# A change to a kernel

A Trainium2 kernel in raw Bass. Each change is traced through the code before it is run; then its result is given, and at the end why.

## The inputs

From the reference program:

~~~python
D_MODEL = 2048
BATCH = 1
SEQ = 256
DEPTH = 2
CTX_LEN = 256
GRID_W = 64
Q_BLOCK = 128
ROPE_THETA = 10000.0
EPS = 1e-6
GQA_HEADS = 8
GQA_KV_HEADS = 2
GQA_GROUP = GQA_HEADS // GQA_KV_HEADS
GQA_HEAD_DIM = 128
GQA_WIDTH = GQA_HEADS * GQA_HEAD_DIM
MLA_HEADS = 8
MLA_NOPE_DIM = 128
MLA_ROPE_DIM = 64
MLA_QK_DIM = MLA_NOPE_DIM + MLA_ROPE_DIM
MLA_V_DIM = 128
MLA_Q_RANK = 512
MLA_KV_RANK = 512
MLA_WIDTH = MLA_HEADS * MLA_V_DIM
D_MIX = GQA_WIDTH + MLA_WIDTH
IN_SIZES = (GQA_WIDTH, GQA_KV_HEADS * GQA_HEAD_DIM, GQA_KV_HEADS * GQA_HEAD_DIM, GQA_WIDTH,
            MLA_Q_RANK, MLA_KV_RANK, MLA_ROPE_DIM, MLA_WIDTH)
D_IN = GQA_WIDTH + 2 * GQA_KV_HEADS * GQA_HEAD_DIM + GQA_WIDTH + MLA_Q_RANK + MLA_KV_RANK + MLA_ROPE_DIM + MLA_WIDTH
D_POOL = D_MODEL // 2
D_ATTN = D_MODEL // 2
D_MIX_2 = D_POOL + D_ATTN
POOL_WINDOWS = (2, 4, 8, 16)
N_POOL_GROUPS = len(POOL_WINDOWS)
POOL_GROUP = D_POOL // N_POOL_GROUPS
DIFF_HEAD_DIM = 64
ROPE_BASE = 10000.0
def setup_inputs(seed=0):
    out = dict(first_inputs(seed))
    for name, value in second_inputs(seed + 1).items():
        if name != "x":
            out[name + "_2"] = value
    return out
def setup_inputs(seed=0):
    import zlib
    import numpy as np
    out = dict(_drawn_inputs(seed))
    spreads = {}
    factors = {'ctx': 3.554,
     'b_ada': 8.0,
     'norm_g': 8.0,
     'q_gain': 8.0,
     'k_gain': 8.0,
     'cq_gain': 8.0,
     'ckv_gain': 8.0,
     'w_uq': 3.374,
     'norm_w_2': 3.827,
     'pool_scale_2': 5.988,
     'q_norm_w_2': 8.0,
     'k_norm_w_2': 8.0,
     'lambda_q1_2': 3.451,
     'lambda_k1_2': 8.0,
     'lambda_k2_2': 7.483,
     'subln_w_2': 35.187}
    for name, (base, spread) in spreads.items():
        noise = np.random.default_rng([zlib.crc32(name.encode()), seed]).standard_normal(out[name].shape)
        drawn = base * np.exp(spread * noise) if base else spread * noise
        out[name] = __import__('jax').numpy.asarray(drawn.astype(out[name].dtype))
    for name, factor in factors.items():
        out[name] = (out[name] * factor).astype(out[name].dtype)
    return out
~~~

## The kernel

This version passes the check below. Parts that the changes do not touch are left out, as marked.

~~~python
from contextlib import ExitStack
import numpy as np
import concourse.bass as bass
from concourse import mybir
P = 128
D = 2048
KC = D // P
S = 256
T = 2 * S
HEADS = 8
HD = 128
KV_HEADS = 2
GQA_GROUP = HEADS // KV_HEADS
RANK = 512
RC = RANK // P
LAYERS = 4
EPS = 1e-6
GRID_W = 64
WINDOWS = (2, 4, 8, 16)
PAD = 8
SLOT = 1024
RAW = 4
SPL = 2
KS = 4
GF = 256
ADA_UNIT = 2048
ADA_ROWS = 3 * D // P
ADA_BLOCKS = 3 * D // 512
# ... lines 29 to 37 stand in the diff
ADA_ORDER = (0, 4, 1, 5, 2, 6, 3, 7, 8, 9, 10, 11)
F32 = mybir.dt.float32
F32R = mybir.dt.float32r
ALU = mybir.AluOpType
ACT = mybir.ActivationFunctionType
AX = mybir.AxisListType
BY_QUARTER = tuple((j, s) for s in range(4) for j in range(2))
PAIRED = ((0, 0), (1, 0), (0, 1), (1, 1), (0, 2), (0, 3), (1, 2), (1, 3))
IN_TURN = tuple((j, s) for j in range(2) for s in range(4))
LAT = slice(S, T)
ALL = slice(0, T)
def lam_init(layer):
    return 0.8 - 0.6 * float(np.exp(-0.3 * layer))
def plan_phases():
    phases = []
    at = dict.fromkeys(("slot", "group", "fd", "fa", "tfull", "ada", "sq", "ms", "root", "apply", "head", "kroot",
                        "knorm", "att", "qk", "sub", "perm", "step", "xsq", "mod"), 0)
    def add(kind, **kw):
        ph = dict(kind=kind, at=dict(at), **kw)
        phases.append(ph)
        return ph
    def linear(name, layer, pairs, toks, mode, evac, dst, ada=0, sync=False, heads=None, att=None, sub=None,
               ahead=0, off=0, ranks=None, mod=""):
        add("linear", name=name, layer=layer, pairs=pairs, toks=toks, mode=mode, evac=evac, dst=dst, ada=ada,
            sync=sync, heads=heads or {}, att=att, sub=sub, ahead=ahead, off=off, ranks=ranks, mod=mod)
        at["mod"] += sum(map(int, mod))
        at["slot"] += 8 * pairs
        at["group"] += 2 * pairs
        at["ada"] += ada
        at["sq"] += sum(1 for h in range(2 * pairs) if squares(name, h))
        if evac in ("copy", "res"):
            at["fd"] += 2 * pairs
        else:
            at["fa"] += 2 * pairs
            at["tfull"] += 2 * pairs
        if evac == "res":
            at["xsq"] += 2 * pairs - 1
        if sub:
            at["sub"] += HEADS
    def attention(layer, comps, scale, slots, both, wide=False):
        spans = [(q0 + qt * P, nk) for q0, nk in ([(S, T), (0, S)] if both else [(S, T)]) for qt in range(S // P)]
        if wide:
            steps = [(2 * pair + e, q0, nk) for pair in range(HEADS // 2) for q0, nk in spans for e in range(2)]
        else:
            steps = [(h, q0, nk) for h in range(HEADS) for q0, nk in spans]
        a = dict(steps=steps, comps=comps, scale=scale, at0=at["att"], qk0=at["qk"], layer=layer, wide=wide)
        assert wide or len(steps) + 1 <= slots
        at["att"] += len(steps)
        at["qk"] += len(steps) * comps
        return a
    def all_stages(groups):
        return {4 * g + s: (kind, j, s) for g, (kind, j) in groups.items() for s in range(4)}
    add("start")
    add("opening")
    at["step"] += KC
    at["apply"] += KC
    at["ada"] += ADA_FIRST
    for layer in range(LAYERS):
        both = layer % 2 == 0
        toks = ALL if both else LAT
        if layer > 0:
            add("root", layer=layer)
            add("apply", layer=layer, name="ada")
            at["apply"] += KC
        q_heads = {7: ("q", 0, 0), 8: ("q", 1, 0), 9: ("q", 0, 1), 11: ("q", 1, 1), 12: ("q", 2, 0), 14: ("q", 2, 1)}
        if layer < 2:
            beside = 0 if layer == 0 else 1
            vec = (lambda m: m) if layer == 0 else (lambda m: "")
            linear("q", layer, 2, toks, "feat", "copy", "Q", heads=q_heads, ahead=5, ada=2 * beside,
                   mod=vec("0000000011111111"))
            linear("kv", layer, 1, ALL, "kv", "copy", "KV", ada=beside, mod=vec("11111210"), heads=all_stages({0: ("q", 3), 1: ("k", 0)}))
            att = attention(layer, 1, HD ** -0.5, 34, both)
            att["first"] = at["slot"]
            linear("cq", layer, 1, toks, "feat", "copy", "C", att=att, ada=beside, mod=vec("11111111"))
            linear("ckv", layer, 1, ALL, "feat", "copy", "C", att=att, off=2, ada=beside, mod=vec("11111111"))
            linear("g_mla", layer, 2, toks, "feat", "silu", "G", att=att, ada=2 * beside, mod=vec("0111111111111111"))
            add("kr", layer=layer, att=att, mod=vec("10"))
            at["mod"] += sum(map(int, vec("10")))
            at["slot"] += 2
            at["group"] += 1
            at["fd"] += 1
            linear("g_gqa", layer, 2, toks, "feat", "gate", "Q", sync=True, ranks="cq", ada=beside, mod=vec("1111121212111000"))
            def count_ranks():
                at["step"] += RC
                at["ms"] += RC
                at["root"] += 1
                at["apply"] += RC
            count_ranks()
            for name, groups, t, turn in (("cq", [("QN", g, "feat") for g in range(4)]
                                           + [("QR", g, "feat") for g in range(2)], toks, ()),
                                          ("ckv", [("KN", g, "feat") for g in range(4)]
                                           + [("VM", g, "tok") for g in range(4)], ALL,
                                           (("KR", 0), ("QR", 0), ("QR", 1), ("QR", 2), ("QR", 3)))):
                add("short", name=name, layer=layer, toks=t, evac=groups, turn=turn,
                    ranks="ckv" if name == "cq" else None)
                at["slot"] += len(groups)
                at["group"] += len(groups)
                at["fd"] += len(groups)
                at["perm"] += len(turn)
                if name == "cq":
# ... lines 138 to 146 stand in the diff
            att = attention(layer, 2, 64 ** -0.5, 34, both)
            att["first"] = at["slot"]
            linear("pool_v", layer, 2, toks, "feat", "copy", "Q", att=att, mod=vec("0101010101010101"))
            add("mix", layer=layer, att=att)
            at["slot"] += 2
# ... lines 152 to 161 stand in the diff
    assert at["mod"] == KC * len(MOD_BLOCKS), at["mod"]
    phases[-1]["end"] = dict(at)
    return phases
def squares(name, group):
    return name in ("q", "k") or (name == "kv" and group == 0)
def build(nc, dram, out):
    PH = plan_phases()
    SLOTS = PH[-1]["end"]["slot"]
    ctx = ExitStack()
    with ctx:
        cursor = [(nc.sbuf_base + 31) // 32 * 32]
        def place(name, shape, dt=F32, at=None):
            words = int(np.prod(shape[1:]))
            if at is None:
                at = cursor[0]
                cursor[0] += (words * 4 + 31) // 32 * 32
                assert cursor[0] <= nc.sbuf_usable_end, (name, cursor[0])
            return nc.alloc_sbuf_tensor_at(name, shape, dt, offset=at)
        h_base = cursor[0]
        hh = place("h_high", [P, KC, T], F32R)
        hl = place("h_low", [P, KC, T], F32R)
        kn = place("k_nope", [P, HEADS, T], at=h_base)
        vm = place("v_mla", [P, 4, HEADS * HD], at=h_base + 16384)
        qn = place("q_nope", [P, HEADS, T], at=h_base + 32768)
        qr = place("q_rope", [P, 4, T], at=h_base + 49152)
        x_base = cursor[0]
        xT = place("x_residual", [P, KC, T])
        craw = place("c_raw", [P, 2 * RC, T], at=x_base)
        c_low = place("c_low", [P, 2 * RC, T], F32R, at=x_base)
        kb = place("k_gqa", [P, KV_HEADS, T], at=x_base + 16384)
        vb = place("v_gqa", [P, 4, KV_HEADS * HD], at=x_base + 20480)
        cqh = place("c_q_high", [P, RC, T], F32R, at=x_base + 16384)
        krb = place("k_rope", [P, 1, T], at=x_base + 24576)
        k2 = place("k_diff", [P, HEADS, T], at=x_base)
        v2 = place("v_diff", [P, 4, HEADS * HD], at=x_base + 16384)
        Q = place("mix_a", [P, HEADS, T])
        G = place("mix_b", [P, HEADS, T])
        raw = place("w_raw", [P, RAW, SLOT])
        whi = place("w_high", [P, SPL, SLOT], F32R)
        wlo = place("w_low", [P, SPL, SLOT], F32R)
        ada_base = cursor[0]
        ada_w = place("ada_w", [P, 2, ADA_UNIT])
        ckh = place("c_kv_high", [P, RC, T], F32R, at=ada_base)
        tmp = place("tmp", [P, 6, T])
        mod_acc = ada_w[:, 0, :].rearrange("p (c f) -> p c f", c=2)
        mod_w = ada_w[:, 1, :].rearrange("p (b f) -> p b f", b=2)
        ada_row = tmp[:, 5, :]
        sc_in = place("cond", [P, KC, 4])
        sc32 = place("cond_silu", [P, KC, 32])
        adaT = place("ada", [P, LAYERS * ADA_ROWS, 4])
        adaB = place("ada_bias", [P, LAYERS * ADA_ROWS])
        mod_scale = place("mod_scale", [P, KC, 2])
        consts = place("consts", [P, 6, P])
        ONES, ONES64, IDENT = consts[:, 0, :], consts[:, 1, :], consts[:, 2, :]
        PERM_HEADS = (consts[:, 3, :], consts[:, 5, :])
        PERM_MLA = consts[:, 4, :]
        ropeA = place("rope_heads", [P, 2, S])
        ropeB = place("rope_mla", [P, 2, S])
        pool_v = place("pool_values", [P, 2, PAD + S + PAD])
        pool_s = place("pool_sums", [P, 2, PAD + S + PAD])
        pool_edge = place("pool_edge", [P, 4, 2, 2, PAD])
        cols = place("gain_cols", [P, N_COLS])
        sel = place("select", [P, 4])
        lam = place("lambda", [P, 8])
        stat = place("softmax_stats", [P, 8, 4])
        eps_col = place("eps", [P, 1])
        x_ms = place("x_mean_square", [P, 8])
        x_rs = place("x_root", [P, 8])
        q_ms = place("q_mean_square", [P, 64])
        q_rs = place("q_root", [P, 64])
        lamv = pool_s[:, :, :].rearrange("p b n -> p (b n)")[:, 0:512].rearrange("p (a b d) -> p a b d", a=4, b=2)
        M = ctx.enter_context(nc.psum_tensor("products", [P, 4, 512], F32))
        SC = ctx.enter_context(nc.psum_tensor("scores", [P, 2, 512], F32))
        B = ctx.enter_context(nc.psum_tensor("turned", [P, 512], F32))
        AD = ctx.enter_context(nc.psum_tensor("modulation", [P, 512], F32))
        def sem(name):
            return ctx.enter_context(nc.semaphore(name))
        raw_landed = [sem(f"raw_landed{i}") for i in range(RAW)]
        ada_landed = [sem(f"ada_landed{i}") for i in range(ADA_RING)]
        high_done, low_done = sem("high_done"), sem("low_done")
# ... lines 242 to 245 left out
        ada_used, ada_rowed = sem("ada_used"), sem("ada_rowed")
# ... lines 247 to 287 left out
        def columns_ready(layer, parts):
            if layer == 0 and parts == 2:
                return ada_ready, ADA_FIRST
            if (layer, parts - 1) in ADA_SPANS:
                return ada_ready, ADA_FIRST + ADA_SPANS.index((layer, parts - 1)) + 1
            return mod_ready, 2 * MOD_SPANS.index((layer, parts - 1)) + 2
# ... lines 294 to 297 left out
        for ph in PH:
            n = {"linear": 2 * ph.get("pairs", 0), "short": len(ph.get("evac", ())), "kr": 1, "mix": 4}.get(
                ph["kind"], 0)
            for g in range(n):
                if ph["kind"] == "linear" and ph["evac"] not in ("copy", "res"):
# ... lines 303 to 309 left out
        for ph in PH:
            FD_AT[ph["at"]["slot"]] = ph["at"]["fd"]
            if ph["kind"] == "linear" and ph["evac"] == "copy":
# ... lines 313 to 320 left out
        for ph in PH:
            if ph["kind"] != "linear":
                continue
            for k, (kind, j, st) in ph["heads"].items():
# ... lines 325 to 327 left out
        for e, layer in enumerate(sorted(v[0] for v in SWAPS.values())):
            SWAP_DMAS.append(SWAP_DMAS[-1] + (2 if layer < 2 else 8))
        PARTS, n_parts = [], 0
        for ph in PH:
# ... lines 332 to 354 left out
        def unit_place(u):
            if u < OPEN_UNITS:
                r = u % ADA_RING
                place = ada_w[:, r - 4, :] if r >= 4 else \
                    (Q, G)[r // 2][:, 4 * (r % 2):4 * (r % 2) + 4, :].rearrange("p t n -> p (t n)")
# ... lines 360 to 362 left out
        for ph in PH:
            if ph["kind"] not in ("linear", "kr"):
                continue
            if ph.get("ada"):
                BLOCKS_DONE[4 * ph["at"]["ada"]] = ph["at"]["mod"] // KC
            p = ph["at"]["mod"]
            for k, count in enumerate(map(int, ph["mod"])):
# ... lines 370 to 375 left out
        BLOCKS_BY_UNITS = {4 * q + 4: ph["at"]["mod"] // KC for ph in PH if ph.get("ada")
                           for q in range(ph["at"]["ada"], ph["at"]["ada"] + ph["ada"])}
        OUT_FIRST = {ph["at"]["mod"] // KC: ph["at"]["slot"] for ph in PH
                     if ph.get("name") == "out" and ph["layer"] == 0}
        def split_beside(pi, t, split):
            beside = {5: {3: 1, 5: 2, 7: 3, 10: 4, 13: 5}, 3: {3: 1, 7: 2, 11: 3}}[PH[pi + 1]["ahead"]]
            if t in beside:
                split(PH[pi + 1]["at"]["slot"] + beside[t])
        def slot_plan(ph, i):
            if opens(ph, i):
                return BY_QUARTER
            return PAIRED if ph["ahead"] and i == 0 else IN_TURN
# ... lines 388 to 397 left out
            s = slot - ph["att"]["first"]
            return s if s <= len(ph["att"]["steps"]) else None
        def scale_col(a, h, q0, e):
            return (h * 4 + q0 // P) * a["comps"] + e
        @block.sync
        def _(sp):
            ws, was = dram["w_slots"], dram["ada_slots"]
            def slot(n):
                if n >= RAW:
                    sp.wait_ge(slot_used, n - RAW + 1)
                sp.dma_start(raw[:, n % RAW, :], ws[n, :, :]).then_inc(raw_landed[n % RAW], 16)
                if n in SWAPS:
                    swap(*SWAPS[n])
                for p in PIECES.get(n - 1, ()):
                    piece(p)
            def piece(p):
                if p >= 2:
                    sp.wait_ge(mod_used, p - 1)
                if p < 2 or UNITS_DONE[p] > UNITS_DONE[p - 2]:
                    sp.wait_ge(ada_used, UNITS_DONE[p])
                sp.dma_start(mod_w[:, p % 2, :], dram["mod_slots"][p, :, :]).then_inc(mod_landed[p % 2], 16)
            def swap(layer, kind, j, e):
                sp.wait_ge(freed_dve, GROUP_FREED[e])
                if kind == "k":
                    sp.wait_ge(k_normed, KNORMS[e] + 1)
                if e > 0:
                    sp.wait_ge(roped, e)
                buf = {"q": (Q, G), "k": (kb, k2)}[kind][layer // 2]
                half = 64 if layer < 2 else 16
                for p in range(0, P, half):
                    sp.dma_start(swapped[p:p + half, :, :], buf[p ^ half:(p ^ half) + half, 2 * j:2 * j + 2, LAT]
                                 ).then_inc(perm_done, 16)
            def unit(u):
                place, landed, _ = unit_place(u)
                if BLOCKS_DONE.get(u, 0) > 0:
                    sp.wait_ge(mod_col, BLOCKS_DONE[u])
                used = u + 1 - (ADA_RING if u < OPEN_UNITS else 2)
                if used > 0:
                    sp.wait_ge(ada_used, used)
                sp.dma_start(place, was[u, :, :]).then_inc(landed, 16)
            def x_again(layer, c0, c1):
                if layer == 0:
                    sp.dma_start(xT[:, c0:c1, :], dram["x0"][:, c0:c1, :]).then_inc(x_in, 16)
                    return
                sp.dma_start(xT[:, c0:c1, LAT], dram["x_scratch"][:, c0:c1, :]).then_inc(x_in, 16)
                if layer < 3:
                    sp.dma_start(xT[:, c0:c1, 0:S], dram["ctx2"][:, c0:c1, :]).then_inc(x_in, 16)
            for pi, ph in enumerate(PH):
                at = ph["at"]
                if ph["kind"] == "linear":
                    n0, u0 = at["slot"], 4 * at["ada"]
                    def round_(i):
                        if opens(ph, i):
                            sp.dma_start(sc_in[:, :, :], dram["cond"]).then_inc(cond_in, 16)
                            sp.dma_start(consts.ap(), dram["consts"]).then_inc(const_in, 16)
                            sp.dma_start(xT[:, :, :], dram["x0"]).then_inc(x_in, 16)
                            for c in range(4):
                                for half in range(2):
                                    for u in range(8 * c + 4 * half, 8 * c + 4 * half + 4):
                                        unit(u)
                                    if c > 0:
                                        slot(2 * c + half)
                                if c == 0:
                                    slot(0)
                                    slot(1)
                            return
                        for k in range(8):
                            slot(n0 + 8 * i + k)
                            if ph["name"] == "out" and ph["layer"] < 2 and (i, k) == (0, 3):
                                for s in ends.values():
                                    sp.wait_ge(s, pi - 2)
                                if ph["layer"] > 0:
                                    sp.wait_ge(x_out, 16 * ph["layer"])
                                x_again(ph["layer"], 0, KR_CHUNK)
                                x_again(ph["layer"], KR_CHUNK + 1, KC)
                            if ph["name"] == "out" and ph["layer"] < 2 and (i, k) == (0, 4):
                                for s in ends.values():
                                    sp.wait_ge(s, pi - 1)
                                x_again(ph["layer"], KR_CHUNK, KR_CHUNK + 1)
                            if ph["name"] == "attn_g" and (i, k) == (0, 5):
# ... lines 478 to 484 stand in the diff
                                    if ADA_AFTER[q] == k:
                                        unit(u0 + 4 * i + q)
                    rounds(ph, round_)
                elif ph["kind"] in ("short", "kr", "mix"):
                    for k in range(len(ph["evac"]) if ph["kind"] == "short" else 2):
                        slot(at["slot"] + k)
        @block.gpsimd
        def _(pool):
            own_n = [0]
            def step(ins):
                ins.then_inc(own_pool, 1)
                own_n[0] += 1
            def own():
                pool.wait_ge(own_pool, own_n[0])
            step(nc.gpsimd.memset(pool_v[:, :, :], 0.0))
            for ph in PH:
                if ph.get("name") != "pool_v":
                    continue
                seg = slice(0, 2) if ph["layer"] % 2 == 0 else slice(1, 2)
                pool.wait_ge(table_in, N_TABLES)
                for n_tile, t in enumerate((6, 7, 4, 5, 2, 3, 0, 1)):
                    w = WINDOWS[t // 2]
                    lo = PAD - w // 2
                    v = Q[:, t, :].rearrange("p (s n) -> p s n", s=2)[:, seg, :]
                    pool.wait_ge(freed_dve, 2 + ph["at"]["fd"] + n_tile // 2 + 1)
                    own()
                    step(nc.gpsimd.tensor_copy(pool_v[:, seg, PAD:PAD + S], v))
                    src, dst, width = pool_v, pool_s, 1
                    while width < w:
                        n = S + w - 2 * width
                        own()
                        step(nc.gpsimd.tensor_tensor(dst[:, seg, lo:lo + n], src[:, seg, lo:lo + n],
                                                     src[:, seg, lo + width:lo + width + n], ALU.add))
                        src, dst, width = dst, src, 2 * width
                    own()
                    step(nc.gpsimd.tensor_scalar(dst[:, seg, 0:S], src[:, seg, lo:lo + S], 1.0 / w, None, ALU.mult))
                    own()
                    for side, a in ((0, 0), (1, S - PAD)):
                        e = dst[:, seg, a:a + PAD]
                        step(nc.gpsimd.tensor_tensor(e, e, pool_edge[:, t // 2, seg, side, :], ALU.mult))
                    own()
                    nc.gpsimd.tensor_tensor(v, dst[:, seg, 0:S], v, ALU.subtract).then_inc(pooled, 1)
                    pool.wait_ge(pooled, 8 * (ph["layer"] - 2) + n_tile + 1)
                    nc.gpsimd.memset(pool_v[:, seg, PAD + S:], 0.0)
                    step(nc.gpsimd.memset(pool_v[:, seg, 0:PAD], 0.0))
        @block.scalar
        def _(act):
            own_n = [0]
            def high(n):
                if n >= SLOTS:
                    return
                act.wait_ge(raw_landed[n % RAW], 16 * (n // RAW + 1))
                if n >= SPL:
                    act.wait_ge(slot_used, n - SPL + 1)
                nc.scalar.copy(whi[:, n % SPL, :], raw[:, n % RAW, :]).then_inc(high_done, 1)
            def row_copy(b, units):
                if b > 0:
                    act.wait_ge(ada_col, b)
                if BLOCKS_BY_UNITS.get(units, 0) > 0:
                    act.wait_ge(mod_col, BLOCKS_BY_UNITS[units])
                act.wait_ge(ada_used, units)
                nc.scalar.copy(ada_row, (quad_bank(b) if b < ADA_FIRST else AD)[:, :]).then_inc(ada_rowed, 1)
            def block_row(n):
                if n - 2 not in BLOCK_END:
                    return
                b = BLOCK_END[n - 2]
                units = UNITS_DONE[KC * b]
                act.wait_ge(ada_col, ADA_FIRST + (units - OPEN_UNITS) // 16)
                if b > 0:
                    act.wait_ge(mod_col, b)
                act.wait_ge(mod_sum, b + 1)
                nc.scalar.copy(ada_row, AD[:, :]).then_inc(mod_rowed, 1)
            def mean_and_root(mean, root, src, inv):
                nc.scalar.activation(mean, src, ACT.Identity, scale=inv, bias=eps_col[:, 0:1])
                return nc.scalar.activation(root, src, ACT.Sqrt, scale=inv, bias=eps_col[:, 0:1])
            def take_squares(complete, half, n, count):
                act.wait_ge(slot_used, complete)
                if count > 0:
                    act.wait_ge(sums_done, count)
                    if KNORMS[count]:
# ... lines 565 to 567 left out
            def rank_side(ph, k):
# ... lines 569 to 583 left out
                if k == 3:
                    for t in range(RC):
                        act.wait_ge(scaled, at["apply"] + t + 1)
                        nc.scalar.copy(high_c[:, t, :], raw_c[:, t, :]).then_inc(part_high, 1)
# ... lines 588 to 629 left out
            def head_side(ph, k):
                kind, j, s = ph["heads"].get(k, (None, 0, 0))
# ... lines 632 to 642 left out
            def att_copy(a, s, src, dst, old):
# ... lines 644 to 647 left out
                nc.scalar.copy(dst[:, 0:nk], src[:, 0:nk]).then_inc(pt_done, 1)
# ... lines 649 to 673 left out
            def sub_side(ph, k):
                if not ph["sub"]:
# ... lines 676 to 678 left out
                if k % 2:
                    act.wait_ge(sub_sum, ph["at"]["sub"] + t + 1)
# ... lines 681 to 684 left out
                if ph["at"]["sub"] + t > 0:
                    act.wait_ge(sub_normed, ph["at"]["sub"] + t)
                nc.scalar.activation(tmp[:, 2, 0:w], G[:, t, toks], ACT.Square).then_inc(sub_sq, 1)
# ... lines 688 to 693 left out
            for pi, ph in enumerate(PH):
                at, kind = ph["at"], ph["kind"]
                handed_over(pi, act)
                if kind == "start":
# ... lines 698 to 701 left out
                    for c in range(2):
                        nc.scalar.copy(stat[:, 7, c:c + 1], sc32[:, c, 0:1]).then_inc(freed_act, 1)
# ... lines 704 to 714 left out
                elif kind == "linear":
                    n0, par0 = at["slot"], at["group"] % 2
                    n = ph["toks"].stop - ph["toks"].start
                    def evac(i, j):
# ... lines 719 to 722 left out
                        if ph["evac"] == "res" and ph["layer"] == 1:
# ... lines 724 to 731 left out
                                    act.wait_ge(x_tile, 2 * ph["layer"] + t + 1)
# ... lines 733 to 739 left out
                        if ph["evac"] == "res" and ph["layer"] < LAYERS - 1 and 2 * i + j == 2 * ph["pairs"] - 1:
                            act.wait_ge(x_tile, 2 * ph["layer"] + 1)
                            nc.scalar.activation(tmp[:, 0, :], xT[:, 4 * i + 2, :], ACT.Square).then_inc(x_tile_sq, 1)
                            return
                        if ph["evac"] not in ("silu", "gate"):
# ... lines 745 to 749 left out
                    def round_(i):
# ... lines 751 to 753 left out
                        for k in range(8):
                            if ph["evac"] == "res" and ph["layer"] < LAYERS - 1 and (i, k) == (ph["pairs"] - 1, 6):
                                root_table()
                            if 8 * i + k >= ph["ahead"]:
# ... lines 758 to 785 left out
                elif kind == "ysplit":
                    layer = ph["layer"]
                    for t in range(2 * HEADS):
                        src = (Q if t < HEADS else G)[:, t % HEADS, ph["toks"]]
                        nc.scalar.copy(hh[:, t, ph["toks"]], src).then_inc(y_high, 1)
# ... lines 791 to 793 left out
                elif kind == "store":
                    layer = ph["layer"]
                    act.wait_ge(freed_dve, 2 + at["fd"])
                    act.dma_start(out if layer == LAYERS - 1 else dram["x_scratch"],
# ... lines 798 to 800 left out
            act.wait_ge(x_out, 16 * LAYERS)
        @block.vector
        def _(dve):
# ... lines 804 to 824 left out
            def span_columns(span):
                dve.wait_ge(ada_col, ADA_FIRST + span + 1)
                layer, part = ADA_SPANS[span]
# ... lines 828 to 934 left out
            def lambda_sums():
# ... lines 936 to 938 left out
                nc.vector.reduce_sum(lam[:, 0:4], lamv[:, :, 0, :], AX.X).then_inc(lam_sum, 1)
# ... lines 940 to 982 left out
            def head_side(ph, k):
                if k not in ph["heads"]:
                    return
                kind, j, s = ph["heads"][k]
# ... lines 987 to 989 left out
                buf = {"q": (Q, G), "k": (kb, k2)}[kind][layer // 2]
# ... lines 991 to 1021 left out
            def att_max(a, s, ring):
# ... lines 1023 to 1025 left out
                for c in range(c0, c0 + comps):
                    dve.wait_ge(sc_done, a["qk0"] + c + 1)
                    src = (M if a["wide"] else SC)[:, c % ring, 0:nk]
                    step(nc.vector.reduce_max(stat[:, c % 8, 0:1], src, AX.X))
# ... lines 1030 to 1056 left out
            def att_output(a, s, o):
                h, q0, _ = a["steps"][s]
                dve.wait_ge(o_done, a["at0"] + s + 1)
                if a["wide"]:
                    g = G[:, h, q0:q0 + P]
                    nc.vector.tensor_tensor(g, o, g, ALU.mult).then_inc(o_read, 1)
                else:
                    dst = (Q if a["comps"] == 1 else G)[:, h, q0:q0 + P]
# ... lines 1065 to 1083 left out
            def sub_side(ph, k):
                if not ph["sub"] or k % 2 == 0:
# ... lines 1086 to 1088 left out
                dve.wait_ge(sub_root, ph["at"]["sub"] + t + 1)
# ... lines 1090 to 1092 left out
                g = G[:, t, toks]
                nc.vector.scalar_tensor_tensor(g, g, cols[:, c:c + 1], tmp[:, 2, 0:w], ALU.mult,
                                               ALU.mult).then_inc(sub_normed, 1)
            for pi, ph in enumerate(PH):
# ... lines 1097 to 1130 left out
                elif kind == "linear":
# ... lines 1132 to 1134 left out
                    if ph["evac"] == "res":
# ... lines 1136 to 1139 left out
                    def evac(i, j):
# ... lines 1141 to 1144 left out
                        if ph["evac"] == "copy":
# ... lines 1146 to 1154 left out
                            else:
                                buf = {"Q": Q, "G": G, "KV": kb, "K2": k2, "C": craw}[ph["dst"]]
# ... lines 1157 to 1165 left out
                        elif ph["evac"] == "res":
                            dve.wait_ge(slot_used, complete)
                            xg = xT[:, :, :].rearrange("p (g t) n -> p g t n", t=2)
                            gate = adaT[:, :, :].rearrange("p (g t) c -> p g t c", t=2)
                            base = (layer * ADA_ROWS + 2 * KC) // 2
                            for t in range(2):
                                for st in ((0, 1) if n == T else (1,)):
                                    c = 2 * (layer // 2) + st
                                    x = xg[:, g, t, st * S:(st + 1) * S]
                                    last = nc.vector.scalar_tensor_tensor(
                                        x, ps[:, t, (st * S if n == T else 0):(st * S if n == T else 0) + S],
                                        gate[:, g + base, t, c:c + 1], x, ALU.mult, ALU.add)
                                if g == 2 * ph["pairs"] - 1 and layer < LAYERS - 1:
# ... lines 1179 to 1184 left out
                            if layer < LAYERS - 1 and g < 2 * ph["pairs"] - 1:
# ... lines 1186 to 1205 left out
                        else:
                            dve.wait_ge(freed_act, 2 + at["fa"] + g + 1)
                            if ph["sub"]:
                                dve.wait_ge(sub_normed, at["sub"] + 2 * g + 2)
                            dst = (Q if ph["dst"] == "Q" else G)[:, :, :].rearrange(
# ... lines 1211 to 1216 left out
                    def round_(i):
# ... lines 1218 to 1220 left out
                        for k in range(8):
                            if 8 * i + k >= ph["ahead"]:
# ... lines 1223 to 1300 left out
                elif kind == "ysplit":
                    for t in range(2 * HEADS):
                        src = (Q if t < HEADS else G)[:, t % HEADS, ph["toks"]]
                        dve.wait_ge(y_high, 2 * HEADS * ph["layer"] + t + 1)
                        nc.vector.tensor_tensor(hl[:, t, ph["toks"]], src, hh[:, t, ph["toks"]].bitcast(F32),
                                                ALU.subtract).then_inc(y_low, 1)
# ... lines 1307 to 1310 left out
        def _(pe):
# ... lines 1312 to 1424 left out
            def head_side(ph, k):
                if k not in ph["heads"]:
                    return
                kind, j, s = ph["heads"][k]
# ... lines 1429 to 1431 left out
                buf = {"q": (Q, G), "k": (kb, k2)}[kind][layer // 2]
# ... lines 1433 to 1464 left out
            def att_scores(a, s, ring):
                h, q0, nk = a["steps"][s]
                q = slice(q0, q0 + P)
                for e in range(a["comps"]):
# ... lines 1469 to 1474 left out
                    else:
                        r = slice(64 * e, 64 * e + 64)
                        ins = nc.tensor.matmul(o, G[r, h, q], k2[r, h, 0:nk], start=True, stop=True)
# ... lines 1478 to 1510 left out
            def sub_side(ph, k):
                if not ph["sub"] or k % 2:
                    return
                t, w = k // 2, ph["toks"].stop - ph["toks"].start
                pe.wait_ge(sub_sq, ph["at"]["sub"] + t + 1)
                nc.tensor.matmul(SC[:, 0, 0:w], ONES, tmp[:, 2, 0:w], start=True, stop=True).then_inc(sub_sum, 1)
            for pi, ph in enumerate(PH):
# ... lines 1518 to 1521 left out
                elif kind == "linear":
# ... lines 1523 to 1601 left out
                    if ph["evac"] == "res" and ph["layer"] < LAYERS - 1:
# ... lines 1603 to 1753 left out
    for layer in range(2):
# ... lines 1755 to 1767 left out
    for layer in range(2):
# ... lines 1769 to 1780 left out
def layout(i):
    def tiles(x):
        return np.ascontiguousarray(x.reshape(-1, KC, P).transpose(2, 1, 0))
    ada = np.stack([i["w_ada"][0], i["w_ada"][1], i["w_ada_2"][0], i["w_ada_2"][1]])
    first = ada[0].reshape(4, 4, P, ADA_BLOCKS, 512).transpose(3, 0, 2, 1, 4)[list(ADA_ORDER[:ADA_FIRST])]
    spans = ada.reshape(LAYERS, KC, P, 3, ADA_UNIT).transpose(0, 3, 1, 2, 4)
    spans = [spans[layer, part].reshape(-1, P, ADA_UNIT) for layer, part in ADA_SPANS]
    blocks = ada.reshape(LAYERS, KC, P, 3, 2, MOD_COLS).transpose(0, 3, 4, 1, 2, 5)
    mods = np.concatenate([blocks[b] for b in MOD_BLOCKS])
    ada = np.concatenate([first.reshape(-1, P, ADA_UNIT)] + spans)
# ... lines 1791 to 1819 left out
~~~

## The check

Each version is built for the chip and then run in the instruction-level simulator with its race detector on. The run must end, and the outputs must be finite and agree with the reference within bounds. A version can fail by a data race, a semaphore race, a deadlock, NaN or inf, wrong values, a read of memory that it has not written, or a refusal by the build. The simulator fills memory that was never written with NaN and refuses most reads of bytes that still belong to an earlier tile.

## Change 1, to the kernel above

~~~diff
--- before.py
+++ after.py
@@ -29,9 +29,9 @@
 ADA_FIRST = 8
 ADA_RING = 6
 OPEN_UNITS = 4 * ADA_FIRST
-ADA_SPANS = ((1, 2), (2, 0), (2, 1), (2, 2), (3, 2))
+ADA_SPANS = ((1, 1), (1, 2), (2, 0), (2, 1), (2, 2), (3, 1), (3, 2))
 ADA_QUADS = ADA_FIRST + 4 * len(ADA_SPANS)
-MOD_SPANS = ((0, 2), (1, 0), (1, 1), (3, 0), (3, 1))
+MOD_SPANS = ((0, 2), (1, 0), (3, 0))
 MOD_COLS = 1024
 MOD_BLOCKS = tuple((layer, part, half) for layer, part in MOD_SPANS for half in range(2))
 MOD_TILES = MOD_COLS // P
@@ -138,9 +138,9 @@
                     count_ranks()
             add("attn", layer=layer, att=attention(layer, 1, (HD + 64) ** -0.5, 0, both, True), name="mla")
         else:
-            ada = 2
+            ada = 2 if layer == 2 else 0
             vec = (lambda m: m) if layer == 2 else (lambda m: "")
-            linear("q", layer, 2, toks, "feat", "copy", "G", heads=q_heads, ahead=5, ada=ada)
+            linear("q", layer, 2, toks, "feat", "copy", "G", heads=q_heads, ahead=5, ada=2)
             linear("k", layer, 2, ALL, "feat", "copy", "K2", ada=ada,
                    heads=all_stages({0: ("q", 3), 1: ("k", 0), 2: ("k", 1), 3: ("k", 2)}))
             linear("v", layer, 2, ALL, "tok", "copy", "V2", mod=vec("1121121121111011"), heads=all_stages({0: ("k", 3)}))
@@ -152,10 +152,9 @@
             at["group"] += 4
             at["fd"] += 4
             linear("pool_g", layer, 2, toks, "feat", "gate", "Q", att=att, mod=vec("0101010101010000"))
-            linear("attn_g", layer, 2, toks, "feat", "gate", "G", sync=True, sub=True)
+            linear("attn_g", layer, 2, toks, "feat", "gate", "G", ada=ada, sync=True, sub=True)
         add("ysplit", layer=layer, toks=toks)
-        linear("out", layer, 4, toks, "feat", "res", "X", ada=4 if layer == 1 else 0, ahead=3,
-               mod="00011211211211110112112112112000" if layer in (0, 2) else "")
+        linear("out", layer, 4, toks, "feat", "res", "X", ada=4 if layer < LAYERS - 1 else 0, ahead=3)
         if layer != 1:
             add("store", layer=layer)
     assert at["ada"] == ADA_QUADS, at["ada"]
@@ -478,7 +477,7 @@
                                 sp.wait_ge(o_done, at["att"])
                                 sp.wait_ge(x_out, 16 * ph["layer"])
                                 x_again(ph["layer"], 0, KC)
-                            if ph["name"] == "out" and ph["layer"] == 1 and i == 0 and k == 0:
+                            if ph["name"] == "out" and ph["layer"] < 2 and i == 0 and k == 0:
                                 sp.wait_ge(slot_used, n0)
                             if i < ph["ada"] and k in ADA_AFTER:
                                 for q in range(4):
~~~

### Trace

1. Hunks in order.
 - Constants: `ADA_SPANS` goes from 5 to 7 entries, gaining (1,1) and (3,1). `MOD_SPANS` goes from 5 to 3. `ADA_QUADS` becomes 8+4*7 = 36, and `MOD_BLOCKS` has 6 entries.
 - Layer 2/3 plan: `ada` is 2 for layer 2 and 0 for layer 3, while `q` keeps a literal 2.
 - `attn_g` gains `ada=ada`. `out` gets `ada=4` for layers 0, 1 and 2 and loses its `mod` strings. Touched: `ada_w`, the AD bank, `ada_used`, `ada_col`.
 - Sync: the wait `slot_used >= n0` now also covers the layer 0 `out`.

2. Does `assert at["ada"] == ADA_QUADS` hold?
 - The opening gives 8; layer 0 `out` makes 12.
 - Layer 1 adds 2+1+1+1+2+1 = 8, giving 20; its `out` makes 24.
 - Layer 2 adds q 2, k 2, attn_g 2, out 4, giving 34.
 - Layer 3 adds q 2, giving 36. It holds.

3. Does `assert at["mod"] == KC * len(MOD_BLOCKS)` hold at 16*6 = 96?
 - Layer 0: q 8, kv 8, cq 8, ckv 8, g_mla 15, kr 1, g_gqa 5+8+3 = 16, giving 64.
 - Layer 2: v 18, pool_v 8, pool_g 6, giving 32.
 - The sum is 96. The two removed strings held 32 ones each, which matches the old 160.

4. Which quads make which span, and is each in time?
 - Span 0 (1,1) is quads 8-11, in layer 0 `out`, before layer 1's apply.
 - Span 1 (1,2) is 12-15, in layer 1 q, kv, cq, before its `out`.
 - Span 2 (2,0) is 16-19. Span 3 (2,1) is 20-23, in layer 1 `out`.
 - Span 4 (2,2) is 24-27, in layer 2 q and k.
 - Span 5 (3,1) is 28-31: attn_g and the first two `out` rounds.
 - Span 6 (3,2) is 32-35: the last two `out` rounds and layer 3 q.
 - The mod stream makes (0,2) and (1,0) in layer 0 and (3,0) in layer 2.
 Every span is computed before the phase that needs it.

5. Do layout and indices agree? `spans[layer, part].reshape(-1, P, ADA_UNIT)` gives 16 units per span after the 32 opening units, so span s starts at unit 32+16s, quad 8+4s. `mods` holds 16 pieces for each of 6 blocks. Both lists drive the layout. The declared DRAM shapes are left out; the printed indices stay within these lengths (144 units, 96 pieces).

6. `columns_ready`: (1,2) now returns `ada_ready`, 8+0+1 = 9. Earlier it returned a mod count that also implied (1,0). Could (1,0) be unready when 9 is reached?
 - `BLOCKS_DONE[32]` = 64//16 = 4, so unit 32 is issued only after `sp.wait_ge(mod_col, 4)`. The columns of (1,0) therefore exist in transposed form before span 0 starts loading.
 - `span_columns` runs on VectorE and waits for `ada_col` 9. The lines writing the mod columns are left out. If they too run on VectorE, they stand before it in a queue that the Trainium skill's PSUM page calls strict FIFO.
 - Layer 3 has the same shape: (3,0) ends at block 6, and unit 112 waits for `mod_col` 6.
 No printed line shows a hole. This remains a small risk.

7. Layer 0 `out` loads units 32-47 into `ada_w`. Who else owns those bytes?
 - `ckh` lies at `ada_base`, 4*512*4 = 8192 bytes, exactly `ada_w[:, 0, :]`. It is consumed by the `ckv` short products in layer 0.
 - Sync runs `slot(n0)`, then `sp.wait_ge(slot_used, n0)`, and only then any `unit(...)`. Slots below n0 include all eight `ckv` groups, so their use is complete.
 - `mod_acc` and `mod_w` cover both halves; `mod_col >= 4` comes after the row copy and column work of the last layer 0 block.
 - Unit 32 also waits for `ada_used >= 31`, and unit 33 for 32.
 The widened condition closes exactly the hazard that the new `ada=4` creates.

8. Can the new wait stall the ring? Slots up to n0 are already issued, and TensorE needs only those below n0 to reach the count. Then slots n0+1 to n0+3 go out for `split_beside` during ysplit, and `x_again` waits come at k = 3 and 4. Layer 1's `out` already has this wait, these `x_again` waits and four quads, with the same `ahead=3`. A third unit of the round would wait for `ada_used` of the first, as it does there. The values of `ADA_AFTER` are left out, but layer 0 adds no dependency that layer 1 lacks.

9. Layer 2: pieces 64-95 meet units at two borders.
 - Piece 64 waits for `ada_used >= UNITS_DONE[64]`, since the unit count rises over that of piece 62. By the plan this is 4*28 = 112, and all 112 units are issued by the end of k, as k keeps two quads.
 - `block_row` for block 4 asks `ada_col` for 8+(112-32)//16 = 13, which is opening 8 plus spans 0-4. That agrees.
 - In `attn_g`, `BLOCKS_DONE[112]` = 96//16 = 6. The last mod piece belongs to slot 11 of `pool_g`, and four zero slots follow, so block 6's row and column work need no slot that sync is holding back.
 - In layer 1, `BLOCKS_BY_UNITS` is 4, the number of blocks made by then. No wait asks for more increments than exist.

10. `OUT_FIRST` is keyed by block 4 and layer 0 `out`'s slot. Block 4 is now (3,0) in layer 2. Its reader is left out; if it is a `slot_used` threshold, it is long met there. The `ckh` protection it may have supplied in layer 0 is covered by step 7.

11. `attn_g` with units: does anything clash?
 - `sub_side` uses `SC[:, 0, ...]` and `tmp[:, 2, ...]`; units use `ada_w` and AD. No row copy falls here, because span 5 ends at quad 31, in `out` round 1. Then `ada_row` is `tmp[:, 5, :]`, while the printed square in `out` uses `tmp[:, 0, :]`.
 - `x_again` at (0,5) waits for `o_done` of `at["att"]`. The 32 steps lie in pool_v, mix and pool_g, whose 34 slots all precede `attn_g`. Sync is not held by a unit there.

12. AD now holds a partial sum across phases: span 5 across ysplit, span 6 across store, root and apply of layer 3. Would another product clear it? The PSUM page of the Trainium skill warns that a starting matmul clears the written bits of its whole bank and quadrant, with no error.
 - Printed users of AD are the unit row and the mod row. No mod block lies between units 112 and 143: pool_g is the last `mod` string.
 - ysplit is copies and subtractions only. TensorE's lines for root and apply are left out, so their bank is unseen; printed square sums name `SC`. Layer 1's `out` already interleaves AD with square tiles.
 No printed line overwrites AD.

13. Span 5 ends in `out` round 1 and span 6 starts in round 2. `row_copy` waits for `ada_used >= units` and the previous `ada_col`, then raises `ada_rowed`. The passing code has a back-to-back border too, cq to ckv in layer 1. TensorE's own wait before restarting AD is left out.

14. Weighing: both counts agree, every printed threshold is reachable, and the span order meets each consumer. The riskiest new access is unit 32's DMA over `ckh` and `mod_acc`; `sp.wait_ge(slot_used, n0)` together with `mod_col >= 4` closes it. What remains is unseen: AD across root and apply, and readiness of (1,0) through `ada_ready`. The forecast is a pass.

Verdict before the run: it passes the check (chance of passing: 77 in 100).

### Result

The version passed the check. It also gave the right result on a Trainium2 chip.

## Why change 1 passed

A near version failed with a data race:

~~~text
RaceCondition: Single-core race (core 0)
WRITE(ada_w_69) without proper synchronization with prior op READ(c_kv_high_70) which is PE instruction #2682, but this WRITE is only synchronized with PE instructions through #2679. The current op is SDMA packets on HWDGE queue of SP (qSPDynamicHW) engines 0,1,2,3,4,5,6,7,8,9,10,11,12,13,14,15 (#199 on engine 0).
Prior Instruction I-13825 :  PE Matmult out=[dt.float32@products_set+1024:[[2048, 128], [1, 256]]] in=[dt.float32r@w_low_68_set:[[2048, 128], [1, 256]], dt.float32r@c_kv_high_70_set:[[2048, 128], [1, 128]]] start_tensor_calc=False stop_tensor_calc=False tile_size=(128, 128) tile_position=(0, 0) 
[cut]
~~~

From that version to this one:

~~~diff
--- before.py
+++ after.py
@@ -478,5 +478,5 @@
                                 sp.wait_ge(x_out, 16 * ph["layer"])
                                 x_again(ph["layer"], 0, KC)
-                            if ph["name"] == "out" and ph["layer"] == 1 and i == 0 and k == 0:
+                            if ph["name"] == "out" and ph["layer"] < 2 and i == 0 and k == 0:
                                 sp.wait_ge(slot_used, n0)
                             if i < ph["ada"] and k in ADA_AFTER:
~~~

The risk lies in `ada=4 if layer < LAYERS - 1 else 0`, which starts unit loads into `ada_w` during layer 0's `out`. `ckh` is placed at `ada_base`: 4 × 512 × 4 = 8192 bytes, exactly `ada_w[:, 0, :]`. TensorE reads it in the `ckv` short products, whose eight slots stand directly before n0, since attention and `ysplit` add no slots.

Without the new condition, `slot(n0)` waits only for `slot_used` n0 − RAW + 1 = n0 − 3, so the last `ckv` slots may still be in use. The unit's waits on `ada_used` and `mod_col` do not count those reads. The near version has that gap. Its message names an SP DMA `WRITE(ada_w_69)` against PE #2682, which reads `c_kv_high_70`, with ordering only through #2679. The exact unit is not printed; likely it is one of layer 0 `out`'s first.

The only differing line extends `sp.wait_ge(slot_used, n0)` to layer 0, before any unit of the phase. The rule comes from the message: a DMA write over bytes that PE reads must be ordered after that read. The Trainium skill's DMA page adds that such waits sit on the issuing sequencer. Before the change layer 0's `out` issued no units, and layer 1's already had this wait.

The trace in hindsight. Step 7 decided it and names the pair that the near version's message shows. Step 6 names the call's arguments, layer and parts, in "(1,2) now returns `ada_ready`, 8+0+1 = 9. Earlier it returned a mod count": the call looks up span (1,1), which now returns 9, after a mod count of 2 × 2 + 2 = 6. Span (1,2) returned 9 before and now returns 10. The question about (1,0) still applies, to (1,1)'s wait. Step 3's "held 32 ones each" is false, though its count stands: the removed string, used by layers 0 and 2, holds 18 ones and 7 twos, which sum to 32.

Steps 6, 8, 9, 10, 12 and 13 lean partly on left-out lines: the column work, `ADA_AFTER`, `UNITS_DONE`, `OUT_FIRST`'s reader and TensorE's use of AD. Step 14 takes unit 32's half of `ada_w` without its printed assignment. The pass settles for this version that these doubts cause no failure in the check; the separate chip run gave the right result.

To carry over. When weight loads move into an earlier phase, find every buffer placed at the same base, and check that the issuing queue waits for the last reader's slot; here the ring's own wait trails by RAW − 1 = 3 slots.
